# A change to a kernel

A Trainium2 kernel in raw Bass. Each change is traced through the code before it is run; then its result is given, and at the end why.

## The inputs

From the reference program:

~~~python
D_MODEL = 1024
BATCH = 1
SEQ = 256
DEPTH = 1
DEC_BATCH = 8
DEC_SEQ = 1
PAST_LEN = 2048
PAGE_SIZE = 128
GDN_HEADS = 4
GDN_DK = 128
GDN_DV = 128
CONV_WIDTH = 4
GDN_CHUNK = 64
MLA_HEADS = 4
MLA_NOPE = 128
MLA_ROPE = 64
MLA_V = 128
MLA_Q_RANK = 384
MLA_KV_RANK = 256
ROPE_THETA = 10000.0
Q_BLOCK = 128
MLA_SCALE = (MLA_NOPE + MLA_ROPE) ** -0.5
MEM_TOKENS = 256
X_HEADS = 4
X_HEAD_DIM = D_MODEL // X_HEADS
N_EXPERTS = 32
TOP_K = 4
D_FF = D_MODEL
SWIGLU_LIMIT = 7.0
SWIGLU_ALPHA = 1.702
NORM_EPS = 1e-6
GDN_QK_W = GDN_HEADS * GDN_DK
GDN_V_W = GDN_HEADS * GDN_DV
CONV_CH = 2 * GDN_QK_W + GDN_V_W
MLA_OUT_W = MLA_HEADS * MLA_V
MIX_WIDTH = GDN_V_W + MLA_OUT_W
IN_SPLITS = (CONV_CH, GDN_V_W, GDN_HEADS, GDN_HEADS, MLA_Q_RANK, MLA_KV_RANK, MLA_ROPE)
IN_COLS = CONV_CH + GDN_V_W + 2 * GDN_HEADS + MLA_Q_RANK + MLA_KV_RANK + MLA_ROPE
kernel_name = 'hybrid_gdn_mla_xmem_moe_step'
~~~

The reference program's inputs, by name, type and shape:

~~~text
x_prompt: float32 [1, 256, 1024]
x_sample: float32 [8, 1, 1024]
state_gdn: float32 [1, 8, 4, 128, 128]
state_conv: float32 [1, 8, 3, 1536]
cache_latent: float32 [160, 1, 128, 256]
cache_krope: float32 [160, 1, 128, 64]
page_table: int32 [8, 16]
cache_mem_k: float32 [1, 8, 256, 4, 256]
cache_mem_v: float32 [1, 8, 256, 4, 256]
mem_prompt: float32 [1, 256, 1024]
norm_mix: float32 [1, 1024]
w_in: float32 [1, 1024, 2760]
conv_w: float32 [1, 4, 1536]
a_log: float32 [1, 4]
dt_bias: float32 [1, 4]
gdn_norm: float32 [1, 128]
q_norm: float32 [1, 384]
w_uq: float32 [1, 384, 4, 192]
kv_norm: float32 [1, 256]
w_uk: float32 [1, 256, 4, 128]
w_uv: float32 [1, 256, 4, 128]
w_out: float32 [1, 1024, 1024]
norm_x: float32 [1, 1024]
mem_norm: float32 [1, 1024]
w_xq: float32 [1, 1024, 1024]
w_xk: float32 [1, 1024, 1024]
w_xv: float32 [1, 1024, 1024]
w_xo: float32 [1, 1024, 1024]
norm_ffn: float32 [1, 1024]
w_router: float32 [1, 1024, 32]
b_router: float32 [1, 32]
w_e1: float32 [1, 32, 1024, 2048]
b_e1: float32 [1, 32, 2048]
w_e2: float32 [1, 32, 1024, 1024]
b_e2: float32 [1, 32, 1024]
norm_final: float32 [1024]
~~~

## The kernel

This version passes the check below. Parts that the changes do not touch are left out, as marked.

~~~python
import numpy as np
import concourse.bass as bass
from concourse import mybir
F32 = mybir.dt.float32
BF16 = mybir.dt.bfloat16
I32 = mybir.dt.int32
ALU = mybir.AluOpType
ACT = mybir.ActivationFunctionType
AX = mybir.AxisListType.X
P = 128
D = 1024
KD = D // P
# ... lines 13 to 15 left out
ROWS = (P, P, DEC)
H = 4
CHUNK = 64
# ... lines 19 to 35 left out
LEVELS = 6
C_ID, C_ONE, C_TRI, C_BLK, C_LVL = 0, 128, 256, 384, 512
C_BEF = C_LVL + LEVELS * P
# ... lines 39 to 47 left out
C_ALL = C_HEAD + H
ARENA = 45680
CACHED = (PAST // P) * (KVR + ROPE)
AT_WIN, AT_HEADS, AT_HIST = 0, 22528, 44032
V_CONV, V_MIX, V_MEM, V_X, V_FFN, V_Q, V_GDN, V_ALL = 0, 48, 56, 64, 72, 80, 83, 84
def constants():
    r = np.arange(P)
    row, col = r[:, None], r[None, :]
# ... lines 56 to 58 left out
    same = row // CHUNK == col // CHUNK
    c[:, C_TRI:C_TRI + P] = (row <= col) & same
    c[:, C_BLK:C_BLK + P] = same
    for m in range(LEVELS):
        c[:, C_LVL + m * P:C_LVL + (m + 1) * P] = (row < col) & ((row ^ col) >> m == 1)
# ... lines 64 to 66 left out
    c[:, C_CH2:C_CH2 + 2] = row // CHUNK == np.arange(2)[None, :]
    for g in range(2):
        c[:, C_SEQ + g * P:C_SEQ + (g + 1) * P] = row == 4 * g + col // 32
    half = ROPE // 2
# ... lines 71 to 84 left out
    def link(self, eng, ins):
        self.n += 1
        ins.then_inc(self.sem, 1)
        eng.wait_ge(self.sem, self.n)
class Arena:
    def __init__(self, tensor, at):
        self.tensor, self.at = tensor, at
# ... lines 92 to 104 left out
def rep1(ap, shape):
    return ap.unsqueeze(1).broadcast_to(shape)
def cols(t):
    return slice(t * P, t * P + ROWS[t])
def build(nc, x_prompt, x_sample, state_gdn, state_conv, cache_latent, cache_krope, page_table,
# ... lines 110 to 126 left out
    cst = keep("cst", [P, C_ALL])
# ... lines 128 to 132 left out
    ps = nc.alloc_psum_tensor("ps", [P, 8, 512], F32)
    def c_(at, n=P, rows=P):
        return cst[0:rows, at:at + n]
    ident = c_(C_ID)
    dve_chain, act_chain, pool_chain = (Chain(sem(n, True)) for n in ("dve_steps", "act_steps", "pool_steps"))
# ... lines 138 to 152 left out
    def norm_steps(tag, src, tiles, gain_at, ready, ready_at, at, dst=None, kept=None, banks=range(8)):
# ... lines 154 to 160 left out
        def squares(act):
# ... lines 162 to 165 left out
            nc.scalar.copy(small[:, 3:4], small[:, 3:4]).then_inc(squared, 1)
            act.wait_ge(varied, 1)
            nc.scalar.activation(small[:, 4:4 + n], small[:, 4:4 + n], ACT.Sqrt).then_inc(rooted, 1)
        def factors(dve):
# ... lines 170 to 172 left out
            dve_chain.link(dve, nc.vector.reciprocal(small[:, 8:8 + n], small[:, 4:4 + n]))
        def scale(dve, i):
            t, place = tiles[i], i % 2 if kept is None else i
            if i >= 2 and kept is None:
                dve.wait_ge(turned, 2 * (i - 1))
            nc.vector.tensor_scalar(xs[0:ROWS[t], place, :], src[0:ROWS[t], t, :], small[0:ROWS[t], 8 + t:9 + t], None, ALU.mult).then_inc(scaled, 1)
        def turn(pe, i):
            r, place = ROWS[tiles[i]], i % 2 if kept is None else i
            pe.wait_ge(scaled, i + 1)
            for j in range(2):
                if 2 * i + j >= nb:
                    pe.wait_ge(emptied, 2 * i + j - nb + 1)
                for k in range(4):
                    last = pe.transpose(ps[:, banks[(2 * i + j) % nb], k * P:k * P + r],
                                        xs[0:r, place, (4 * j + k) * P:(4 * j + k + 1) * P], c_(C_ID, r, r))
# ... lines 188 to 225 left out
    row = heads.take([P, TOK])
# ... lines 227 to 301 left out
    KV_BANKS = ((2, 7), (0, 1))
    SC_BANKS = (4, 5, 6, 3)
    LAT_BANKS = ((0, 1), (2, 7))
    def lat_bank(t, i, a, r):
        if t < 2:
            return ps[:, LAT_BANKS[t][i], a:a + r]
        return ps[:, 5, 256 * i + a // 4:256 * i + a // 4 + r]
    def lat_out(t, i, n, r):
        if t < 2:
            return ps[:, LAT_BANKS[t][i], 0:n * P].rearrange("p (k n) -> p k n", k=n)
        return ps[:, 5, 256 * i:256 * i + 32 * n].rearrange("p (k n) -> p k n", k=n)[:, :, 0:r]
    mx = small[:, 30:38]
    ap = {n: sem("att_" + n) for n in ("scored", "max", "exp", "probs", "turned", "pt_ready", "out")}
    def rope(dve, dst, src, tmp, cos, sin):
        half = ROPE // 2
        x1, x2 = (src[..., 0:half], src[..., half:ROPE])
        o1, o2 = (dst[..., 0:half], dst[..., half:ROPE])
        nc.vector.tensor_tensor(o1, x1, cos, ALU.mult)
        dve_chain.link(dve, nc.vector.tensor_tensor(tmp, x2, sin, ALU.mult))
        nc.vector.tensor_tensor(o1, o1, tmp, ALU.subtract)
        dve_chain.link(dve, nc.vector.tensor_tensor(o2, x2, cos, ALU.mult))
        dve_chain.link(dve, nc.vector.tensor_tensor(tmp, x1, sin, ALU.mult))
        return nc.vector.tensor_tensor(o2, o2, tmp, ALU.add)
    TILES = PAST // P
    cached = Arena(arena, 0)
    lat_slots, kr_slots = [], []
    for _ in range(2):
        lat_slots.append(cached.take([P, TILES, KVR]))
        kr_slots.append(cached.take([P, TILES, ROPE]))
    lat_slots.append(Arena(arena, AT_LATENT).take([P, TILES, KVR]))
    kr_slots.append(Arena(arena, AT_SLOTS + 10 * 1024).take([P, TILES, ROPE]))
    NSLOT = len(lat_slots)
    seq_loaded = [sem(f"sequence_slot{i}_loaded", True) for i in range(NSLOT)]
    lat_rows = cache_latent.rearrange("n l (r s) d -> (n l r) (s d)", r=P // NPAGE)
    kr_rows = cache_krope.rearrange("n l (r s) d -> (n l r) (s d)", r=P // NPAGE)
    def load_sequence(pool, b):
        for slots, rows in ((lat_slots, lat_rows), (kr_slots, kr_rows)):
            pool.indirect_dma_start(slots[b % NSLOT].rearrange("p i n -> p (i n)"), None, rows,
                                    bass.IndirectOffsetOnAxis(ap=idx[:, b:b + 1].bitcast(mybir.dt.uint32), axis=0)).then_inc(seq_loaded[b % NSLOT], 16)
    cos3 = cst[:, C_COS:C_COS + NT * 32].rearrange("p (t n) -> p t n", t=NT)
    sin3 = cst[:, C_SIN:C_SIN + NT * 32].rearrange("p (t n) -> p t n", t=NT)
    G_CUM, G_TOT, G_CH, G_SMP, G_BSMP, G_LEFT = 0, 8, 16, 32, 64, 96
# ... lines 344 to 355 stand in the diff
    g1 = {n: sem("gdn_" + n) for n in (
        "squared", "summed", "added", "rooted", "inverted", "neg_abs", "exp", "plus1", "ln", "gates", "sums", "sums_read",
        "exp_sums", "rows_exp", "rows_made", "rows_off", "row_min", "dec_exp", "betas", "betas_read", "turned", "turned_read",
        "products")}
    with nc.Block() as block:
        @block.sync
        def _(sp):
            for t in range(2):
                sp.dma_start(res[:, t, :], x_prompt[0, t * P:(t + 1) * P, :]).then_inc(tile_loaded[t], 16)
            sp.dma_start(res[0:DEC, 2, :], x_sample[:, 0, :]).then_inc(tile_loaded[2], 16)
            for k in range(KD):
                sp.dma_start(win[:, k, :], w_in[0, k * P:(k + 1) * P, :]).then_inc(w_in_loaded[k], 16)
            sp.dma_start(hist, state_conv[0].rearrange("b j c -> (b j) c")).then_inc(hist_loaded, 16)
            sp.dma_start(cst[:, P:C_ALL], const_f32[:, P:C_ALL]).then_inc(const_loaded, 16)
            sp.wait_ge(hist_moved, 1)
            sp.dma_start(pgi, page_table.rearrange("b j -> j b"), allow_slow_non_contiguous=True).then_inc(ml["pages"], 16)
            sp.dma_start(kvn[:, :], kv_norm[0].partition_broadcast(P)).then_inc(ml["kvn_loaded"], 16)
            sp.dma_start(alog[:, :], a_log[0].partition_broadcast(P)).then_inc(decay_loaded, 16)
            sp.dma_start(dtb[:, :], dt_bias[0].partition_broadcast(P)).then_inc(decay_loaded, 16)
            sp.dma_start(uq, w_uq[0].rearrange("(k p) h n -> p k h n", p=P)).then_inc(ml["uq_loaded"], 16)
            store(sp, conv_sample[0, :, 0:2, :], state_conv[0, :, 1:3, :])
            sp.wait_ge(tail_moved, 3)
            store(sp, conv_prompt[0, 0], tail[0:3, :])
            store(sp, conv_sample[0, :, 2, :], tail[3:3 + DEC, :])
            sp.wait_ge(ml["lat_ready"], NT)
            store(sp, lat_prompt[0, 0].rearrange("(t p) n -> p t n", p=P), rest[:, 0:2, CKV0:CKV0 + KVR])
            store(sp, lat_sample[:, 0, 0, :], rest[0:DEC, 2, CKV0:CKV0 + KVR])
            store(sp, kr_prompt[0, 0].rearrange("(t p) n -> p t n", p=P), kr[:, 0:2, :])
            store(sp, kr_sample[:, 0, 0, :], kr[0:DEC, 2, :])
            sp.wait_ge(rest_proj, 7)
            sp.dma_start(uk, w_uk[0].rearrange("(k p) h n -> p k h n", p=P)).then_inc(ml["w_loaded"], 16)
            sp.dma_start(uv, w_uv[0].rearrange("(k p) h n -> p k h n", p=P)).then_inc(ml["w_loaded"], 16)
            sp.wait_ge(stored, n_stored[0])
        @block.gpsimd
        def _(pool):
            pool.wait_ge(ml["idx"], 1)
            pool.wait_ge(rest_proj, 7)
            load_sequence(pool, 0)
        @block.tensor
        def _(pe):
            pe.wait_ge(ident_loaded, 16)
            pe.wait_ge(gain_loaded, 16)
            pe.transpose(ps[:, 5, 0:KD], gain_row[:, :], c_(C_ID, KD, KD)).then_inc(gain_turned, 1)
            for t in range(2):
                pe.wait_ge(tile_loaded[t], 16)
                for j in range(2):
                    for k in range(4):
                        last = pe.transpose(ps[:, 2 * t + j, k * P:(k + 1) * P], res[:, t, (4 * j + k) * P:(4 * j + k + 1) * P], ident)
# ... lines 404 to 444 left out
            def rest_part(n, ks):
                t, (a, b), bank = REST_ORDER[n]
                for k in ks:
                    last = pe.matmul(ps[:, bank, 0:b - a], xnT[:, k, cols(t)], win[:, k, CONV + a:CONV + b],
# ... lines 449 to 456 left out
            for j in range(3):
                for c in range(4):
                    last = pe.transpose(ps[0:3 + DEC, j, c * P:(c + 1) * P], raw[:, 4 * j + c, :], ident)
# ... lines 460 to 529 left out
            for t in range(2):
                for h in range(H):
                    last = pe.matmul(ps[:, (6, 3)[t], h * P:(h + 1) * P], beta_k[:, 4 * t + h:4 * t + h + 1].broadcast_to([P, P]), ident, start=True, stop=True)
# ... lines 533 to 540 left out
            for t in range(2):
                if t == 1:
                    pe.wait_ge(ml["k_moved"], H)
                for h in range(H):
                    pe.transpose(ps[:, KV_BANKS[t][0], h * P:(h + 1) * P], qkv[:, H + h, cols(t)], ident)
                for h in range(H):
                    last = pe.transpose(ps[:, KV_BANKS[t][1], h * P:(h + 1) * P], qkv[:, 2 * H + h, cols(t)], ident)
# ... lines 548 to 565 left out
            for h in range(H):
                for k in range(2):
                    last = pe.transpose(ps[:, 4 + h // 2, (2 * (h % 2) + k) * P:(2 * (h % 2) + k + 1) * P], uk[:, k, h, :], ident)
# ... lines 569 to 577 left out
            for h in range(H):
# ... lines 579 to 586 left out
                for j in range(3):
                    last = pe.transpose(ps[:, SC_BANKS[h], j * P:(j + 1) * P], sc[:, h, j * P:(j + 1) * P], ident)
                last.then_inc(ap["turned"], 1)
            for h in range(H):
                pe.wait_ge(ap["pt_ready"], h + 1)
                bank = SC_BANKS[h]
                pe.matmul(ps[:, bank, 0:P], vtok[:, 0, h * P:(h + 1) * P], pT[:, h, 0:P], start=True, stop=True)
                pe.matmul(ps[:, bank, P:SEQ], vtok[:, 0, h * P:(h + 1) * P], pT[:, h, P:SEQ], start=True, stop=False)
                pe.matmul(ps[:, bank, P:SEQ], vtok[:, 1, h * P:(h + 1) * P], pT[:, h, SEQ:384], start=False, stop=True).then_inc(ap["out"], 1)
        @block.vector
        def _(dve):
            link = lambda ins: dve_chain.link(dve, ins)
# ... lines 599 to 665 left out
            link(nc.vector.tensor_tensor(a3, rest[:, :, A0:A0 + H], rep1(dtb[:, :], [P, NT, H]), ALU.add))
# ... lines 667 to 708 left out
            link(nc.vector.scalar_tensor_tensor(g, gw[:, 5, :].rearrange("p (t h) -> p t h", h=H), -1.0,
                                                rep1(alog[:, :], [P, NT, H]), ALU.mult, ALU.mult))
            link(nc.vector.tensor_copy(own16[:, 0:H], gw[0:DEC, 6, 2 * H:3 * H]))
            nc.vector.tensor_tensor(g_chunk, rep(gw[:, 6, 0:2 * H], [P, 2 * H, 2]), rep1(c_(C_CH2, 2), [P, 2 * H, 2]), ALU.mult)
            nc.vector.tensor_tensor(diag16, rep(own16, [DEC, 4 * H, DEC]), rep1(c_(C_ID, DEC, DEC), [DEC, 4 * H, DEC]), ALU.mult).then_inc(g1["gates"], 1)
# ... lines 714 to 720 left out
            link(nc.vector.tensor_tensor(gsb[:, G_LEFT:G_LEFT + 8], gsb[:, G_TOT:G_TOT + 8], gsb[:, 0:8], ALU.subtract))
            nc.vector.tensor_copy(small[:, 62:63], gsb[:, 0:1]).then_inc(g1["sums_read"], 1)
            for t in range(2):
                dve.wait_ge(g1["rows_exp"], t + 1)
                last = nc.vector.tensor_tensor(decT[:, t], ps[:, (6, 3)[t], :].rearrange("p (h n) -> p h n", h=H),
                                               rep(gsb[:, 4 * t:4 * t + 4], [P, H, P]), ALU.subtract)
            dve_chain.link(dve, last)
# ... lines 728 to 730 left out
            for t in range(NT):
# ... lines 732 to 734 left out
                link(rope(dve, qr[0:r, t, :].rearrange("p (h n) -> p h n", h=H), rows_, rt[0:r, t], rep1(cos3[0:r, t, :], [r, H, 32]),
                          rep1(sin3[0:r, t, :], [r, H, 32])))
# ... lines 737 to 746 left out
                    last = nc.vector.scalar_tensor_tensor(decT[:, t, h], decT[:, t, h], rk[:, t, H + h:H + h + 1], c_(C_TRI), ALU.mult, ALU.mult)
            link(last)
            for t in range(2):
                dve.wait_ge(g1["betas"], t + 1)
                nc.vector.tensor_tensor(LT[:, t], decT[:, t], ps[:, (6, 3)[t], :].rearrange("p (h n) -> p h n", h=H), ALU.mult).then_inc(g1["betas_read"], 1)
            for t in range(2):
                dve.wait_ge(g1["turned"], t + 1)
                kt, vt = (ps[:, bank, :].rearrange("p (h n) -> p h n", h=H) for bank in KV_BANKS[t])
                nc.vector.tensor_tensor(kbe[:, t], kt, rep(gw[:, 0, 4 * t:4 * t + 4], [P, H, P]), ALU.mult)
                nc.vector.tensor_tensor(kd[:, t], kt, rep(left_k[:, 4 * t:4 * t + 4], [P, H, P]), ALU.mult)
                nc.vector.tensor_tensor(vb[:, t], vt, rep(gw[:, 7, 4 * t:4 * t + 4], [P, H, P]), ALU.mult).then_inc(g1["turned_read"], 1)
            dve.wait_ge(ml["qr_moved"], NT)
            nc.vector.tensor_copy(qrp[0:ROPE, 0, :, 0:H].rearrange("p b h -> p h b"), qrT[0:ROPE, :, SEQ:TOK])
            nc.vector.tensor_copy(qrp[ROPE:P, 1, :, 0:H].rearrange("p b h -> p h b"), qrT[0:ROPE, :, SEQ:TOK])
            def negative_max(h):
                dve.wait_ge(ap["scored"], h + 1)
                for a in (0, SEQ):
                    nc.vector.tensor_tensor(sc[:, h, a:a + P], ps[:, SC_BANKS[h], a:a + P], c_(C_CAUS), ALU.add)
                link(nc.vector.tensor_copy(sc[:, h, P:SEQ], ps[:, SC_BANKS[h], P:SEQ]))
                m = mx[:, 2 * h:2 * h + 2]
                nc.vector.tensor_reduce(m[:, 0:1], sc[:, h, 0:P], AX, ALU.max)
                link(nc.vector.tensor_reduce(m[:, 1:2], sc[:, h, P:384], AX, ALU.max))
                nc.vector.tensor_scalar(m, m, -MLA_SCALE, None, ALU.mult).then_inc(ap["max"], 1)
            def scaled(h):
                dve.wait_ge(ap["exp"], h + 1)
                total = small[:, 38 + 2 * h:40 + 2 * h]
                link(nc.vector.reciprocal(total, total))
                nc.vector.tensor_scalar(sc[:, h, 0:P], sc[:, h, 0:P], total[:, 0:1], None, ALU.mult)
                nc.vector.tensor_scalar(sc[:, h, P:384], sc[:, h, P:384], total[:, 1:2], None, ALU.mult).then_inc(ap["probs"], 1)
            for h in range(H):
                negative_max(h)
            scaled(0)
            dve.wait_ge(ml["ql_made"], 1)
            for k in range(2):
                last = nc.vector.tensor_copy(qlp[:, k, :, 0:H].rearrange("p b h -> p h b"), ps[:, 6, k * 32:k * 32 + 32].rearrange("p (h b) -> p h b", h=H))
            last.then_inc(ml["ql_ready"], 1)
            for h in range(1, H):
                scaled(h)
            dve.wait_ge(ml["snew"], 1)
            nc.vector.tensor_tensor(snew, ps[0:DEC, 3, 0:DEC * H].rearrange("p (b h) -> p b h", b=DEC), rep(c_(C_ID, DEC, DEC), [DEC, DEC, H]), ALU.mult).then_inc(ml["snew_read"], 1)
            for t in range(2):
                dve.wait_ge(g1["products"], t + 1)
# ... lines 789 to 796 stand in the diff
            act.dma_start(gain_row[:, :], norm_mix[0].rearrange("(k p) -> k p", p=P)).then_inc(gain_loaded, 16)
            for at, v, n in ((V_MIX, norm_mix, KD), (V_MEM, mem_norm, KD), (V_X, norm_x, KD),
                             (V_FFN, norm_ffn, KD), (V_Q, q_norm, 3), (V_GDN, gdn_norm, 1)):
                act.dma_start(vrow[at:at + n, :], v[0].rearrange("(k p) -> k p", p=P)).then_inc(vec_loaded, 16)
            act.dma_start(vrow[V_CONV:V_MIX, :], conv_w[0].rearrange("j (c p) -> (j c) p", p=P)).then_inc(vec_loaded, 16)
            act.wait_ge(small_cleared, 1)
            act_chain.link(act, nc.scalar.activation(small[:, 49:50], small[:, 48:49], ACT.Sqrt))
            for t in range(NT):
                act.wait_ge(tile_loaded[t], 16)
                act_chain.link(act, nc.scalar.activation(junk_x[0:ROWS[t], :], res[0:ROWS[t], t, :], ACT.Square, accum_out=small[0:ROWS[t], t:t + 1]))
            nc.scalar.activation(small[:, 4:4 + NT], small[:, 0:NT], ACT.Sqrt, scale=1.0 / D, bias=small[:, 48:49]).then_inc(x_rooted, 1)
            act.wait_ge(x_factors, 1)
            act.wait_ge(rest_cleared, 1)
            act.wait_ge(rest_proj, 1)
            for j in range(4):
                last = nc.scalar.activation(rest[0:DEC, 2, QUARTER * j:QUARTER * (j + 1)], ps[32 * j:32 * j + DEC, 7, 0:QUARTER], ACT.Copy,
                                            scale=small[32 * j:32 * j + DEC, 11:12])
            last.then_inc(rest_moved, 1)
            def rest_out(n):
                t, (a, b), bank = REST_ORDER[n]
                act.wait_ge(rest_proj, n + 2)
                nc.scalar.activation(rest[:, t, a:b], ps[:, bank, 0:b - a], ACT.Copy, scale=small[:, 8 + t:9 + t]).then_inc(rest_moved, 1)
            def latent_squares(t):
                for at, n, a in ((CQ0, QR, 12), (CKV0, KVR, 15)):
                    act_chain.link(act, nc.scalar.activation(junk[:, 0:n], rest[:, t, at:at + n], ACT.Square, accum_out=small[:, a + t:a + t + 1]))
            rest_out(0)
            rest_out(1)
            act.wait_ge(rest_moved, 3)
            latent_squares(2)
            latent_squares(0)
            act.wait_ge(conv_done, 1)
            nc.scalar.activation(sig, qkv[:, :, :], ACT.Sigmoid).then_inc(sig_done, 1)
            rest_out(2)
            rest_out(3)
            act.wait_ge(qk_ready, 1)
            nc.scalar.activation(sq[:, :, :], qkv[:, 0:2 * H, :], ACT.Square).then_inc(g1["squared"], 1)
            act.wait_ge(rest_moved, 5)
            latent_squares(1)
            nc.scalar.copy(small[:, 60:61], small[:, 59:60]).then_inc(ml["squared"], 1)
            act.wait_ge(ml["var"], 1)
            nc.scalar.activation(small[:, 18:24], small[:, 18:24], ACT.Sqrt).then_inc(ml["root"], 1)
            rest_out(4)
# ... lines 839 to 854 left out
            def nope_out(h):
                act.wait_ge(ml["proj"], h + 1)
                nc.scalar.copy(qnT[:, h, :], ps[:, h % 2, 0:TOK]).then_inc(ml["proj_moved"], 1)
# ... lines 858 to 861 left out
            for t in range(NT):
                r = ROWS[t]
                act.wait_ge(ml["qr_turned"], t + 1)
                nc.scalar.copy(qrT[0:ROPE, :, cols(t)], ps[0:ROPE, QR_BANKS[t], :].rearrange("p (h n) -> p h n", h=H)[:, :, 0:r]).then_inc(ml["qr_moved"], 1)
            for h in range(H):
                act.wait_ge(ml["k_made"], h + 1)
                nc.scalar.copy(knT[:, h, :], ps[:, h % 2, 0:SEQ]).then_inc(ml["k_moved"], 1)
            for t in range(2):
                act.wait_ge(ml["v_made"], t + 1)
                nc.scalar.copy(vtok[:, t, :], ps[:, 4 + t, :]).then_inc(ml["v_moved"], 1)
            def exps(h):
                act.wait_ge(ap["max"], h + 1)
                for i, (a, b) in enumerate(((0, P), (P, 384))):
# ... lines 875 to 880 left out
            for i in range(2):
                act.wait_ge(ml["uk_turned"], i + 1)
                nc.scalar.copy(ukT[:, 2 * i:2 * i + 2, :].rearrange("p h n -> p (h n)"), ps[:, 4 + i, :]).then_inc(ml["uk_moved"], 1)
            exps(2)
            exps(3)
            for h in range(H):
                act.wait_ge(ap["turned"], h + 1)
                nc.scalar.copy(pT[:, h, :], ps[:, SC_BANKS[h], 0:384]).then_inc(ap["pt_ready"], 1)
            for h in range(H):
                act.wait_ge(ap["out"], h + 1)
                nc.scalar.copy(yT[:, H + h, 0:SEQ], ps[:, SC_BANKS[h], 0:SEQ])
# ... lines 892 to 895 left out
    def sampled_pe(pe, k):
        b, m = k // 4, k % 4
        def turn(p):
# ... lines 899 to 902 left out
            for j in range(2):
                pe.transpose(ps[:, 5, j * P:(j + 1) * P], lat[:, tile, j * P:(j + 1) * P], ident)
            pe.transpose(ps[:, 5, 2 * P:3 * P], krc[:, tile:tile + 2, :].rearrange("p i n -> p (i n)"), ident).then_inc(sa["even_turned"], 1)
            if n > 0:
                pe.wait_ge(sa["odd_moved"], n)
            for j in range(2):
                last = pe.transpose(ps[:, 6, j * P:(j + 1) * P], lat[:, tile + 1, j * P:(j + 1) * P], ident)
# ... lines 910 to 932 left out
        if b > 0 and m == 1:
# ... lines 934 to 936 left out
            for j in range(4):
                last = pe.transpose(ps[:, 4, j * P:(j + 1) * P], Pb[:, j * P:(j + 1) * P], ident)
# ... lines 939 to 948 left out
    def sampled_dve(dve, k):
        b, m = k // 4, k % 4
        if b > 0 and m == 1:
            dve.wait_ge(sa["scored"], 4 * b)
            dve_chain.link(dve, nc.vector.tensor_reduce(lmax[:, b - 1:b], ps[:, 7, :], AX, ALU.max))
# ... lines 954 to 962 left out
    def sampled_act(act, k):
        b, m = k // 4, k % 4
        def even(p):
            act.wait_ge(sa["even_turned"], 2 * k + p + 1)
            if k >= 2:
                act.wait_ge(sa["scored"], k - 1)
            nc.scalar.copy(KT[:, k % 2, p, 0:3 * P], ps[:, 5, 0:3 * P]).then_inc(sa["even_moved"], 1)
        if b < DEC:
            even(0)
        if b > 0 and m == 1:
            act.wait_ge(sa["max"], b)
            if b > 1:
                act.wait_ge(sa["p_turned"], b - 1)
            nc.scalar.activation(Pb[:, :], ps[:, 7, :], ACT.Exp, bias=nmax[:, b - 1:b], scale=MLA_SCALE,
                                 accum_out=lsum[:, b - 1:b]).then_inc(sa["exp"], 1)
        if b < DEC:
            even(1)
        if b > 0 and m == 3:
            act.wait_ge(sa["pv_done"], b)
            nc.scalar.copy(acc[:, b - 1, :], ps[:, 4, 0:KVR]).then_inc(sa["acc_moved"], 1)
    def sampled_pool(pool, k):
        b, m = k // 4, k % 4
        if 0 < b <= DEC - NSLOT and m == 2:
            pool.wait_ge(sa["pv_done"], b)
            load_sequence(pool, b - 1 + NSLOT)
    AFTER_Y, AFTER_Z = 1, 1
    STEP_SCAN = (AFTER_Y + AFTER_Z) * (LEVELS - 1)
    PER_CHUNK = 2
    PER_HEAD = 2
    STEP_HEAD = STEP_SCAN + 2 * PER_CHUNK * (SEQ // CHUNK)
    STEP_REST = STEP_HEAD + 2 + PER_HEAD * H
    assert STEP_REST <= STEPS
    def level_steps(m, after_z):
        k = (AFTER_Y + AFTER_Z) * (m - 1)
        return range(k + AFTER_Y, k + AFTER_Y + AFTER_Z) if after_z else range(k, k + AFTER_Y)
    def head_steps(h):
        k = STEP_HEAD + 2 + PER_HEAD * h
        return range(k, k + PER_HEAD)
    def chunk_steps(i, second):
        k = STEP_SCAN + PER_CHUNK * (2 * i + second)
        return range(k, k + PER_CHUNK)
    x_turned, x_ready = sem("inv_turned"), sem("inv_x_ready")
    c_ready, y_made, y_moved, z_made = sem("inv_c_ready"), sem("inv_y_made"), sem("inv_y_moved"), sem("inv_z_made")
    uw_made = sem("uw_made")
# ... lines 1007 to 1028 stand in the diff
            for padded, x in ((kz, k_s), (qz, q_s)):
                dve_chain.link(dve, nc.vector.memset(padded, 0.0))
                nc.vector.tensor_copy(padded.rearrange("p h b n -> p h (b n)")[:, :, 0:DEC * DEC:DEC + 1], x)
            nc.vector.tensor_tensor(qk, q_s, k_s, ALU.mult)
            for t in range(2):
                dve.wait_ge(uw_made, t + 1)
                nc.vector.tensor_copy(u[:, t], ps[:, t, :].rearrange("p (h n) -> p h n", h=H))
                nc.vector.tensor_copy(wT[:, t], ps[:, 2 + t, :].rearrange("p (h n) -> p h n", h=H))
        @block.scalar
        def _(act):
            for m in range(1, LEVELS):
                for t in range(2):
# ... lines 1041 to 1047 stand in the diff
        @block.sync
        def _(sp):
            sp.dma_start(st[:, :, :], state_gdn[0].rearrange("b h k v -> k (b h) v")).then_inc(state_loaded, 16)
        @block.gpsimd
        def _(pool):
            for b in range(1, NSLOT):
                load_sequence(pool, b)
            for k in range(STEP_SCAN):
# ... lines 1056 to 1064 stand in the diff
                    if m > 1:
# ... lines 1066 to 1089 stand in the diff
    with nc.Block() as block:
        @block.scalar
        def _(act):
            for k in range(STEP_SCAN, STEP_HEAD):
                sampled_act(act, k)
        @block.gpsimd
        def _(pool):
            for k in range(STEP_SCAN, STEP_HEAD):
                sampled_pool(pool, k)
        @block.vector
        def _(dve):
            for i in range(NC):
                t, r = i // 2, CHUNK * (i % 2)
                rows = slice(r, r + CHUNK)
                if i == 0:
                    nc.vector.tensor_copy(vnew[rows, t], u[rows, t]).then_inc(v_ready, 1)
                else:
                    dve.wait_ge(seen, i)
                    nc.vector.tensor_tensor(vnew[rows, t], u[rows, t], ps[rows, 0, :].rearrange("p (h n) -> p h n", h=H), ALU.subtract).then_inc(v_ready, 1)
                for k in chunk_steps(i, 0):
                    sampled_dve(dve, k)
                dve.wait_ge(add_made, i + 1)
                for h in range(H):
                    made = ps[:, 1, h * P:(h + 1) * P]
                    a = G_CH + 2 * (4 * t + h) + i % 2
                    if i == 0:
                        last = nc.vector.tensor_copy(S[:, h, :], made)
                    else:
                        last = nc.vector.scalar_tensor_tensor(S[:, h, :], S[:, h, :], eg[:, a:a + 1], made, ALU.mult, ALU.add)
                last.then_inc(s_ready, 1)
                for k in chunk_steps(i, 1):
                    sampled_dve(dve, k)
        @block.tensor
        def _(pe):
            for i in range(NC):
                t, r = i // 2, CHUNK * (i % 2)
                rows = slice(r, r + CHUNK)
                if i > 0:
                    pe.wait_ge(s_ready, i)
                    for h in range(H):
                        last = pe.matmul(ps[rows, 0, h * P:(h + 1) * P], wT[:, t, h, rows], S[:, h, :], start=True, stop=True)
                    last.then_inc(seen, 1)
                for k in chunk_steps(i, 0):
# ... lines 1133 to 1151 left out
    def load_w_out(sp, half):
        k = slice(4 * half, 4 * half + 4)
        sp.dma_start(wout[:, k], w_out[0, 512 * half:512 * (half + 1)].rearrange("(k p) n -> p k n", p=P)).then_inc(wout_loaded, 16)
    gn = {n: sem("gnorm_" + n) for n in ("sig", "var", "root", "ready", "turned")}
    place = Arena(arena, AT_HEADS)
    osq, sig = place.take([P, NT * H, P]), place.take([P, NT, H * P])
    o3 = otok[:, :, :, :].rearrange("p t h n -> p (t h) n")
    sm = {n: sem("smp_" + n) for n in ("seen", "read", "outer", "updated")}
    with nc.Block() as block:
# ... lines 1161 to 1187 left out
        def _(dve):
            link = lambda ins: dve_chain.link(dve, ins)
# ... lines 1190 to 1201 left out
            nc.vector.tensor_tensor(delta, rep1(drow, [P, DEC, P]), rep(own_row, [P, DEC, P]), ALU.mult)
# ... lines 1203 to 1236 left out
        def _(pe):
            for i, a in ((1, 0), (2, P)):
                for h in range(H):
                    pe.matmul(ps[32 * h:32 * h + DEC, 1, a:a + P], qkv[:, i * H + h, SEQ:TOK], ident, start=True, stop=True, tile_position=(0, 32 * h))
# ... lines 1241 to 1252 left out
            for h in range(H):
                if h >= 2:
                    pe.wait_ge(sm["updated"], h - 1)
                rows = slice(32 * h, 32 * h + DEC)
# ... lines 1257 to 1270 left out
    place = Arena(arena, AT_HEADS)
    m8 = place.take([DEC, 4, 32])
    l8 = place.take([DEC, 4, 32])
    own, top, tot = (place.take([DEC, H]) for _ in range(3))
    coef8 = place.take([DEC, 4, 32])
    part = place.take([DEC, 4, H])
    ownm = place.take([DEC, DEC, H])
    csel = place.take([P, DEC, H])
    oLT = place.take([P, 2, DEC, H])
    def join_products(pe, stage):
        if stage == 0:
            pe.transpose(ps[0:DEC, 7, 0:P], lmax, ident)
            pe.transpose(ps[0:DEC, 7, P:2 * P], lsum, ident).then_inc(jn["turned"], 1)
# ... lines 1284 to 1307 left out
    def join_weights(dve):
        link = lambda ins: dve_chain.link(dve, ins)
# ... lines 1310 to 1316 left out
        nc.vector.tensor_tensor(part, m8[:, :, 0:H], rep1(top, [DEC, 4, H]), ALU.subtract)
        nc.vector.tensor_tensor(own, own, top, ALU.subtract).then_inc(jn["max"], 1)
# ... lines 1319 to 1324 left out
        nc.vector.tensor_tensor(coef8[:, :, 0:H], part, rep1(tot, [DEC, 4, H]), ALU.mult)
        nc.vector.tensor_tensor(ownm, rep1(own, [DEC, DEC, H]), rep(c_(C_ID, DEC, DEC), [DEC, DEC, H]), ALU.mult).then_inc(jn["coef"], 1)
# ... lines 1327 to 1329 left out
        nc.vector.tensor_tensor(csel, csel, rep1(c_(C_HEAD, H), [P, DEC, H]), ALU.mult).then_inc(jn["ready"], 1)
# ... lines 1331 to 1336 left out
    def no_more(engine, stage=None):
        pass
    def add_projection(tag, src, w, loaded, at, sync, vector, tensor=no_more, scalar=no_more):
# ... lines 1340 to 1424 left out
    with nc.Block() as block:
# ... lines 1426 to 1435 left out
        def _(pe):
# ... lines 1437 to 1450 left out
            for j in range(4):
                for k in range(2):
                    for t in range(2):
                        b = 2 * j + k
                        last = pe.transpose(ps[:, 2 + j, (2 * k + t) * P:(2 * k + t + 1) * P], mk[:, t, b * P:(b + 1) * P], ident)
# ... lines 1456 to 1496 left out
    with nc.Block() as block:
# ... lines 1498 to 1502 left out
        def _(pe):
# ... lines 1504 to 1516 left out
            for h in range(H):
                pe.wait_ge(cx["probs"], h + 1)
                for q in range(2):
                    for s in range(2):
                        last = pe.transpose(ps[:, h, s * SEQ + q * P:s * SEQ + (q + 1) * P], scx[:, 2 * h + q, s * P:(s + 1) * P], ident)
# ... lines 1522 to 1530 left out
        def _(act):
            act.wait_ge(stored, keys_stored[0])
            for c in range(KD):
                act.wait_ge(cx["q_made"], c + 1)
                nc.scalar.copy(qxT[:, c, :], ps[:, c % 4, 0:TOK]).then_inc(cx["q_moved"], 1)
# ... lines 1536 to 1542 left out
        def _(dve):
            link = lambda ins: dve_chain.link(dve, ins)
# ... lines 1545 to 1567 left out
    PAIRS = NE // 2
# ... lines 1569 to 1645 left out
    with nc.Block() as block:
# ... lines 1647 to 1694 left out
        def _(pe):
# ... lines 1696 to 1704 left out
            def expert_bias(it, a, banks):
                mine = pick[:, bass.ds(pe.snap((it % PAIRS) * P), P)] if type(it) is not int else pick[:, 0:P]
                for i, bank in enumerate(banks):
                    pe.matmul(ps[:, bank, :], mine, b1[:, a + i * 512:a + (i + 1) * 512], start=True, stop=True)
# ... lines 1709 to 1731 left out
            def output(it):
                pe.wait_ge(lp["act"], it + 1)
                for k in range(KD):
                    last = pe.transpose(ps[:, 6 + k // 4, (k % 4) * P:(k % 4 + 1) * P], lin[:, k * P:(k + 1) * P], ident)
# ... lines 1736 to 1764 left out
            def turn_keys(m):
# ... lines 1766 to 1771 left out
                for k in range(KD):
                    last = pe.transpose(ps[:, 2 * (m % 2) + k // 4, (k % 4) * P:(k % 4 + 1) * P], Kx[:, n % G, s, k * P:(k + 1) * P], ident)
# ... lines 1774 to 1782 left out
            def project(t, n, bank, steps):
                for k in steps:
                    last = pe.matmul(ps[:, bank, :], oxT[:, k, cols(t)], wxo[:, k, n * 512:(n + 1) * 512], start=(k == 0), stop=(k == KD - 1))
                if KD - 1 in steps:
                    last.then_inc(mo["made"], 1)
            def turn(t, half, bank):
                for k in range(4):
                    last = pe.transpose(ps[:, bank, k * P:(k + 1) * P], res[:, t, (4 * half + k) * P:(4 * half + k + 1) * P], ident)
                last.then_inc(mo["turned"], 1)
            def logits(t, bank, steps):
                for k in steps:
                    last = pe.matmul(ps[0:ROWS[t], bank, 0:NE], xT[:, k, cols(t)], wr[:, k, :], start=(k == 0), stop=(k == KD - 1))
                if KD - 1 in steps:
                    last.then_inc(mo["logits"], 1)
            def positions(t, bank, before):
                r = ROWS[t]
                for i, j in enumerate(before):
                    pe.matmul(ps[0:r, bank, 64:64 + NE], c_(C_ONE, r), sel[:, j, :], start=(i == 0), stop=False)
                pe.matmul(ps[0:r, bank, 64:64 + NE], c_(C_BEF, r, r), sel[0:r, t, :], start=not before, stop=True).then_inc(mo["pos"], 1)
# ... lines 1802 to 1811 left out
            for s in range(2):
                last = pe.transpose(ps[:, 5, s * P:(s + 1) * P], pS[:, s * P:(s + 1) * P], ident)
# ... lines 1814 to 1831 left out
            for g in range(2):
                pe.wait_ge(sx["o_moved_act"], g + 1)
                pe.wait_ge(sx["o_moved_dve"], g + 1)
                for k in range(KD):
                    last = pe.transpose(ps[:, (6, 2)[g] + k // 4, (k % 4) * P:(k % 4 + 1) * P], outs[g][:, k // 4, (k % 4) * P:(k % 4 + 1) * P], ident)
# ... lines 1837 to 1868 left out
            for i, j in enumerate((0, 2)):
                pe.matmul(ps[:, 4, 64:64 + NE], c_(C_ONE), sel[:, j, :], start=(i == 0), stop=False)
            for i, j in enumerate((0, 2)):
# ... lines 1872 to 1894 left out
            def last_turn(half):
                pe.wait_ge(fn["act"], half + 1)
                for k in range(4):
                    last = pe.transpose(ps[:, 6 + half, k * P:(k + 1) * P], lin[:, (4 * half + k) * P:(4 * half + k + 1) * P], ident)
# ... lines 1899 to 1938 left out
        def _(act):
            def pair(it):
                act.wait_ge(lp["gt_turned"], it + 1)
                nc.scalar.copy(gT[:, 0:2, :], ps[:, 4, 0:2 * P].rearrange("p (t n) -> p t n", t=2))
                nc.scalar.copy(gT[:, 2, 0:DEC], ps[:, 4, 2 * P:2 * P + DEC]).then_inc(lp["gt_ready"], 1)
# ... lines 1944 to 1946 left out
                nc.scalar.copy(aT[:, 0:4, :].rearrange("p k n -> p (k n)"), ps[:, 6, :]).then_inc(lp["a_act"], 1)
                wait_y(act, it)
                nc.scalar.copy(ye[:, 0:512], ps[:, 4, :]).then_inc(lp["y_act"], 1)
# ... lines 1950 to 1957 left out
            def cast_part(t, i, a=0, b=D):
                return nc.scalar.copy(x_part(t, i)[:, a:b], left[t][:, a:b])
            for m in range(2 * DEC):
# ... lines 1961 to 1964 left out
                nc.scalar.copy(KTx[:, n % 2, 0:4, (m % 2) * P:(m % 2 + 1) * P], ps[:, 2 * (m % 2), :].rearrange("p (k n) -> p k n", k=4)).then_inc(sx["moved_act"], 1)
# ... lines 1966 to 1970 left out
            nc.scalar.copy(b1[:, :], bias[:, :]).then_inc(mo["bias_cast"], 1)
            act.wait_ge(mo["bias_left"], 1)
            nc.scalar.copy(b1[NE:2 * NE, :], bias[NE:2 * NE, :])
            nc.scalar.copy(b1[2 * NE:3 * NE, :], bias[2 * NE:3 * NE, :]).then_inc(mo["bias_cast"], 1)
# ... lines 1975 to 1978 left out
            nc.scalar.copy(outs[0][:, 0], ps[:, 6, :]).then_inc(sx["o_moved_act"], 1)
            act.wait_ge(mo["bias_left"], 2)
            nc.scalar.copy(b1[2 * NE:3 * NE, :], bias[2 * NE:3 * NE, :]).then_inc(mo["bias_ready"], 1)
            act.wait_ge(sx["out"], 2)
            nc.scalar.copy(outs[1][:, 0], ps[:, 2, :]).then_inc(sx["o_moved_act"], 1)
# ... lines 1984 to 1998 left out
            nc.scalar.copy(middle, left_s).then_inc(mo["part"], 1)
# ... lines 2000 to 2020 left out
            for j in range(4):
                last = nc.scalar.copy(resq[32 * j:32 * j + DEC, :], res[0:DEC, 2, j * D // 4:(j + 1) * D // 4])
# ... lines 2023 to 2029 left out
            nc.scalar.copy(gT[:, 0:2, :], ps[:, 4, 0:2 * P].rearrange("p (t n) -> p t n", t=2))
            nc.scalar.copy(gT[:, 2, 0:DEC], ps[:, 4, 2 * P:2 * P + DEC]).then_inc(lp["gt_ready"], 1)
# ... lines 2032 to 2034 left out
            nc.scalar.copy(aT[:, 0:4, :].rearrange("p k n -> p (k n)"), ps[:, 6, :]).then_inc(fn["a_act"], 1)
# ... lines 2036 to 2039 left out
            nc.scalar.copy(ye[:, 0:512], ps[:, 4, :]).then_inc(lp["y_act"], 1)
# ... lines 2041 to 2046 left out
            for j in range(4):
                last = nc.scalar.copy(res[0:DEC, 2, j * D // 4:(j + 1) * D // 4], resq[32 * j:32 * j + DEC, :])
# ... lines 2049 to 2061 left out
        def _(pool):
            def take_off(t, part, a=0, b=D):
                nc.gpsimd.tensor_tensor(left[t][:, a:b], left[t][:, a:b], part[:, a:b], ALU.subtract).then_inc(mo["left"], 1)
# ... lines 2065 to 2075 left out
            nc.gpsimd.tensor_tensor(bias[:, :], bias[:, :], b1[:, :], ALU.subtract).then_inc(mo["bias_left"], 1)
            pool.wait_ge(mo["bias_cast"], 2)
            nc.gpsimd.tensor_tensor(bias[2 * NE:3 * NE, :], bias[2 * NE:3 * NE, :], b1[2 * NE:3 * NE, :], ALU.subtract).then_inc(mo["bias_left"], 1)
# ... lines 2079 to 2091 left out
        def _(dve):
            link = lambda ins: dve_chain.link(dve, ins)
            def join(t, n, bank):
                r = res[:, t, n * 512:(n + 1) * 512]
                nc.vector.tensor_tensor(r, r, ps[:, bank, :], ALU.add).then_inc(mo["joined"], 1)
            def take_out(t, half, bank):
                nc.vector.tensor_copy(xT[:, 4 * half:4 * half + 4, cols(t)], ps[:, bank, :].rearrange("p (k n) -> p k n", k=4)).then_inc(mo["moved"], 1)
# ... lines 2099 to 2102 left out
            def choose(t, bank):
                r = ROWS[t]
                link(nc.vector.scalar_tensor_tensor(LG[0:r, t, 0:NE], ps[0:r, bank, 0:NE], stat[0:r, 9 + t:10 + t], br[0:r, :], ALU.mult, ALU.add))
# ... lines 2106 to 2110 left out
            def place_in(t, bank):
                r = ROWS[t]
                first = slot[0:r, t, 0:NE]
                return nc.vector.scalar_tensor_tensor(first, ps[0:r, bank, 64:64 + NE], 1.0, sel[0:r, t, :], ALU.add, ALU.mult)
# ... lines 2115 to 2224 left out
            def tables(done):
                for x in range(2):
                    for t in range(NT):
                        q = ROWS[t] if t < 2 else QROWS
                        io = c_(C_IOTA, SLOTS, q)
                        place, mine = bass.ds(done * 2 + x, 1), bass.ds((done % PAIRS) * 2 + x, 1)
                        last = nc.vector.tensor_scalar(picked[0:q, t, 64 * x:64 * x + 64], io, slot[0:q, t, place], None, ALU.is_equal)
                        if x == 1 and t == NT - 1:
                            last.then_inc(lp["picked"], 1)
                        last = nc.vector.tensor_scalar(gated[0:q, t, 64 * x:64 * x + 64], io, slot[0:q, t, place], gate[0:q, t, mine], ALU.is_equal, ALU.mult)
# ... lines 2235 to 2286 left out
            last_step = lambda ins: dve_chain.link(dve, ins)
            nc.vector.memset(small[:, 7:8], 1.0)
            nc.vector.memset(small[:, 14:15], EPS)
            for half in range(2):
# ... lines 2291 to 2295 left out
                h = slice(512 * half, 512 * half + 512)
# ... lines 2297 to 2331 left out
def kernel(**inputs):
# ... lines 2333 to 2339 left out
    args += [nc.dram_tensor(f"out_{i}", s, F32, kind="ExternalOutput").ap() for i, s in enumerate(OUTPUTS)]
# ... lines 2341 to 2343 left out
~~~

## The check

Each version is built for the chip and then run in the instruction-level simulator with its race detector on. The run must end, and the outputs must be finite and agree with the reference within bounds. A version can fail by a data race, a semaphore race, a deadlock, NaN or inf, wrong values, a read of memory that it has not written, or a refusal by the build. The simulator fills memory that was never written with NaN and refuses most reads of bytes that still belong to an earlier tile.

## Change 1, to the kernel above

~~~diff
--- before.py
+++ after.py
@@ -344,12 +344,19 @@
     slots = Arena(arena, AT_SLOTS)
     decT, X, CT, qTe, iT, kd, LT, kbe, vb, XT = (slots.take([P, 2, H, P]) for _ in range(10))
     Y, u, vnew, wT = decT, decT, X, CT
+    def own_blocks(whole):
+        return whole.rearrange("p t h n -> p (t h n)")[:, 0:2 * H * CHUNK].rearrange("p (t h n) -> p t h n", t=2, h=H)
+    Xc, CTc, XTc, Yc = (own_blocks(whole) for whole in (X, CT, XT, Y))
+    HALVES = (slice(0, CHUNK), slice(CHUNK, P))
     for_sample = Arena(arena, AT_SLOTS)
     kz, qz = (keepers.take([P, H, DEC, DEC]) for _ in range(2))
     qk = keepers.take([P, H, DEC])
     delta = for_sample.take([P, DEC, P])
-    def level(m):
-        return rep1(c_(C_LVL + m * P), [P, H, P])
+    def level_part(dve, m, t):
+        for half in HALVES:
+            mask = cst[half, C_LVL + m * P + half.start:C_LVL + m * P + half.stop]
+            last = nc.vector.tensor_tensor(CTc[half, t], LT[half, t, :, half], rep1(mask, [CHUNK, H, CHUNK]), ALU.mult)
+        return last
     g, beta = gw[:, 6, :].rearrange("p (t h) -> p t h", h=H), gw[:, 7, :].rearrange("p (t h) -> p t h", h=H)
     state_loaded = sem("state_loaded", True)
     decay_loaded = sem("decay_loaded")
@@ -789,8 +796,9 @@
                 kk, qk = (ps[:, bank, :].rearrange("p (h n) -> p h n", h=H) for bank in KV_BANKS[t])
                 link(nc.vector.tensor_tensor(LT[:, t], LT[:, t], kk, ALU.mult))
                 nc.vector.tensor_tensor(iT[:, t], decT[:, t], qk, ALU.mult)
-                link(nc.vector.tensor_tensor(CT[:, t], LT[:, t], level(0), ALU.mult))
-                nc.vector.tensor_tensor(XT[:, t], rep1(ident, [P, H, P]), CT[:, t], ALU.subtract)
+                link(level_part(dve, 0, t))
+                for half in HALVES:
+                    nc.vector.tensor_tensor(XTc[half, t], rep1(ident[half, half], [CHUNK, H, CHUNK]), CTc[half, t], ALU.subtract)
         @block.scalar
         def _(act):
             act.dma_start(cst[:, 0:P], const_f32[:, 0:P]).then_inc(ident_loaded, 16)
@@ -1007,22 +1015,23 @@
     with nc.Block() as block:
         @block.vector
         def _(dve):
+            of_heads = lambda bank: ps[:, bank, 0:H * CHUNK].rearrange("p (h n) -> p h n", h=H)
             for t in range(2):
-                dve_chain.link(dve, nc.vector.tensor_tensor(CT[:, t], LT[:, t], level(1), ALU.mult))
+                dve_chain.link(dve, level_part(dve, 1, t))
                 dve.wait_ge(x_turned, t + 1)
-                nc.vector.tensor_copy(X[:, t], ps[:, 2 + t, :].rearrange("p (h n) -> p h n", h=H)).then_inc(x_ready, 1)
+                nc.vector.tensor_copy(Xc[:, t], of_heads(2 + t)).then_inc(x_ready, 1)
             for m in range(1, LEVELS):
                 if m + 1 < LEVELS:
                     for t in range(2):
                         dve.wait_ge(y_made, 2 * (m - 1) + t + 1)
-                        nc.vector.tensor_tensor(CT[:, t], LT[:, t], level(m + 1), ALU.mult).then_inc(c_ready, 1)
+                        level_part(dve, m + 1, t).then_inc(c_ready, 1)
                 for k in level_steps(m, False):
                     sampled_dve(dve, k)
                 for t in range(2):
                     dve.wait_ge(z_made, 2 * (m - 1) + t + 1)
                     if m + 1 < LEVELS:
-                        nc.vector.tensor_tensor(X[:, t], X[:, t], ps[:, t, :].rearrange("p (h n) -> p h n", h=H), ALU.subtract)
-                    nc.vector.tensor_tensor(XT[:, t], XT[:, t], ps[:, 2 + t, :].rearrange("p (h n) -> p h n", h=H), ALU.subtract).then_inc(x_ready, 1)
+                        nc.vector.tensor_tensor(Xc[:, t], Xc[:, t], of_heads(t), ALU.subtract)
+                    nc.vector.tensor_tensor(XTc[:, t], XTc[:, t], of_heads(2 + t), ALU.subtract).then_inc(x_ready, 1)
                 for k in level_steps(m, True):
                     sampled_dve(dve, k)
             q_s, k_s = (qkv[:, i * H:(i + 1) * H, SEQ:TOK] for i in range(2))
@@ -1041,7 +1050,7 @@
                     act.wait_ge(y_made, 2 * (m - 1) + t + 1)
                     if m > 1:
                         act.wait_ge(z_made, 2 * (m - 2) + t + 1)
-                    nc.scalar.copy(Y[:, t], ps[:, t, :].rearrange("p (h n) -> p h n", h=H)).then_inc(y_moved, 1)
+                    nc.scalar.copy(Yc[:, t], ps[:, t, 0:H * CHUNK].rearrange("p (h n) -> p h n", h=H)).then_inc(y_moved, 1)
                 for after_z in (False, True):
                     for k in level_steps(m, after_z):
                         sampled_act(act, k)
@@ -1056,9 +1065,12 @@
                 sampled_pool(pool, k)
         @block.tensor
         def _(pe):
+            def block_of(bank, h, half):
+                return ps[half, bank, h * CHUNK:(h + 1) * CHUNK]
             for t in range(2):
                 for h in range(H):
-                    last = pe.transpose(ps[:, 2 + t, h * P:(h + 1) * P], XT[:, t, h, :], ident)
+                    for half in HALVES:
+                        last = pe.matmul(block_of(2 + t, h, half), XTc[half, t, h, :], ident[half, half], start=True, stop=True)
                 last.then_inc(x_turned, 1)
             for m in range(1, LEVELS):
                 for t in range(2):
@@ -1066,24 +1078,29 @@
                         pe.wait_ge(c_ready, 2 * (m - 2) + t + 1)
                     pe.wait_ge(x_ready, 2 * (m - 1) + t + 1)
                     for h in range(H):
-                        last = pe.matmul(ps[:, t, h * P:(h + 1) * P], CT[:, t, h, :], X[:, t, h, :], start=True, stop=True)
+                        for half in HALVES:
+                            last = pe.matmul(block_of(t, h, half), CTc[half, t, h, :], Xc[half, t, h, :], start=True, stop=True)
                     last.then_inc(y_made, 1)
                 for k in level_steps(m, False):
                     sampled_pe(pe, k)
                 for t in range(2):
                     pe.wait_ge(y_moved, 2 * (m - 1) + t + 1)
                     for h in range(H):
-                        if m + 1 < LEVELS:
-                            pe.matmul(ps[:, t, h * P:(h + 1) * P], XT[:, t, h, :], Y[:, t, h, :], start=True, stop=True)
-                        last = pe.matmul(ps[:, 2 + t, h * P:(h + 1) * P], Y[:, t, h, :], XT[:, t, h, :], start=True, stop=True)
+                        for half in HALVES:
+                            if m + 1 < LEVELS:
+                                pe.matmul(block_of(t, h, half), XTc[half, t, h, :], Yc[half, t, h, :], start=True, stop=True)
+                            last = pe.matmul(block_of(2 + t, h, half), Yc[half, t, h, :], XTc[half, t, h, :], start=True, stop=True)
                     last.then_inc(z_made, 1)
                 for k in level_steps(m, True):
                     sampled_pe(pe, k)
             for t in range(2):
                 pe.wait_ge(x_ready, 2 * (LEVELS - 1) + t + 1)
                 for h in range(H):
-                    pe.matmul(ps[:, t, h * P:(h + 1) * P], XT[:, t, h, :], vb[:, t, h, :], start=True, stop=True)
-                    last = pe.matmul(ps[:, 2 + t, h * P:(h + 1) * P], kbe[:, t, h, :], XT[:, t, h, :], start=True, stop=True)
+                    for half in HALVES:
+                        pe.matmul(ps[half, t, h * P:(h + 1) * P], XTc[half, t, h, :], vb[half, t, h, :], start=True, stop=True)
+                for h in range(H):
+                    for half in HALVES:
+                        last = pe.matmul(ps[:, 2 + t, h * P + half.start:h * P + half.stop], kbe[half, t, h, :], XTc[half, t, h, :], start=True, stop=True)
                 last.then_inc(uw_made, 1)
     NC = SEQ // CHUNK
     seen, v_ready, add_made, s_ready = (sem(n) for n in ("scan_seen", "scan_v_ready", "scan_add_made", "scan_s_ready"))
~~~

### Trace

1. The hunks in order:
 - Setup: `own_blocks` makes `[P, 2, H, 64]` views `Xc, CTc, XTc, Yc` over the first 512 floats of X, CT, XT and Y. `level_part` replaces `level`.
 - First block, vector: level 0 and the first XT go into compact views.
 - Second block, vector: level 1 goes into a compact view; the X copy and the updates read 256 columns of banks 0 to 3.
 - Scalar: the Y copy reads 256 columns of bank t.
 - Tensor: a transpose becomes matmuls by `ident[half, half]`. The y and z products become 64x64 products, and the last u and w products have K=64.
 - Semaphores x_turned, x_ready, y_made, c_ready, y_moved, z_made and uw_made keep their counts.

2. Does dropping the off-diagonal blocks lose values? The mask is `(row < col) & ((row ^ col) >> m == 1)` with m from 0 to 5. The largest allowed `row ^ col` is 63, so row and column lie in one 64-chunk. `XT = ident - CT` is then block diagonal, and so are all products. For half 1, m=2, the mask slice is columns C_LVL+256+64 to C_LVL+256+128, rows 64 to 127: the right diagonal block. `LT[half, t, :, half]` is `[64, 4, 64]`, matching the mask broadcast. Nothing is lost.

3. Shapes and bytes of the views. `whole` flattens to 1024 floats. The slice `0:512` splits as t=2, h=4, n=64. `Xc[:, 0]` is floats 0 to 255 and `Xc[:, 1]` is 256 to 511. These are disjoint from each other and inside one slot, so no growth in space occurs. A changed fact is that t=1's compact data now lies in the area of full t=0.

4. That overlap matters where a full name is written: `Y, u, vnew, wT = decT, decT, X, CT`. Can `u[:, 0]` (floats 0 to 511 of decT) overwrite `Yc[:, 1]` still being read? The last reader of `Yc[:, 1]` is z for m=5, t=1, which raises z_made to 10. The vector queue waits for `2*(5-1)+1+1 = 10` before its last XTc update, and only later writes u. Closed.
 `wT[:, 0]` covers `CTc[:, 0]` and `CTc[:, 1]`. Their last reads are the y products of m=5, before y_made 10. The scalar copy and z follow from that, and the vector queue passed z_made 10. Closed.
 `vnew` overlies X and is first written in the next block. XT has no full alias, so the final products for t=1 may read `XTc[:, 1]` while u and wT of t=0 are copied.

5. Does Yc overwrite live decT? The last printed read of decT is `iT[:, t] = decT * qk` in the first block. Yc is first written in the second block, after y_made. Within the first block, `CTc` and `XTc` overlap neither decT nor LT.

6. The same-engine dependency in `level_part`: two instructions, only the second linked. `XTc[half 0]` reads what the first wrote. The Trainium skill's ScalarE/VectorE queues are strict FIFO, and its VectorE page says a semaphore or one intervening vector operation removes the stale read. The first write has both: the second half's instruction and the wait on it. The same holds for c_ready and x_ready, which sit on the last instruction. `CTc[half, t]` for half 1 is covered by the link itself.
 Input quadrants: LT and the mask both start at partition 0, or both at 64. Ident and CTc do likewise.

7. First trip, m=1. PE writes bank 2 with eight products for t=0, `out = XTc.T @ I`, which is X. x_turned becomes 1. The vector engine copies `of_heads(2)`, 256 columns on 128 partitions: all written, four heads times two halves. x_ready becomes 1. PE waits for `x_ready >= 1`, and the level 1 CTc was linked before that copy. The y product writes bank 0 columns 0 to 255, and y_made becomes 1. The scalar copy waits for that and reads only those columns. y_moved becomes 1 and z writes banks 0 and 2. The vector engine waits for z_made 1 before reading both, and raises x_ready to 3.

8. Middle trip, m=3. c_ready wait is `2*1+t+1`: 3 and 4. Level 2 gave increments 1 and 2, level 3 gives 3 and 4. x_ready wait is 5 and 6: two from the copy, then two for each of m=1 and m=2. The scalar waits for z_made 3 and 4 before overwriting Yc. Last trip, m=5: c_ready wait 7 and 8, given by m=4's `level_part(dve, 5, t)`. No level 6 is formed. Banks 0 and 1 get no z product, matching the skipped X update. The final products wait for x_ready 11 and 12, given by m=5's updates. Counts agree and no increment was added.

9. Algebra. Y is `CTc.T @ Xc`. The X correction is `XTc.T @ Yc`, and the XT correction is `Yc.T @ XTc`, each per half. These are the old operands restricted to their blocks. For u, out rows in the half are the sum over the same half of `XT[k,i] vb[k,:]`: shape `[64, 128]`, into `ps[half, t, h*P:(h+1)*P]`. For w, `kbe[half]` is lhsT `[64, 128]` and `XTc[half]` is `[64, 64]`. The output has 128 partitions at columns `h*P + half`. Both halves together fill 512 columns, so the full copies to u and wT read only written data.

10. Legality. Each new matmul has both SBUF operands at the same start, 0 or 64, with K=64. Outputs start at 0 or 64, or at 0 with 128 partitions. The Trainium skill on TensorE allows row and column starts at 0, 32, 64 and 96, matched to the operands' start partitions. Output widths are 64 or 128 fp32, within one bank. How `pe.matmul` infers row position 64 is not printed. Column position 64 is already inferred for `ps[rows, 0, ...]`.

11. Accumulation bits. Every new product has `start=True, stop=True`. A start clears bits, not data, over the bank's quadrants. No group stays open, so neighbouring heads and halves keep their values.

12. Bank conflicts inside TensorE. In y and z, half 0 writes partitions 0 to 63 and half 1 writes 64 to 127 of one bank. These are different quadrants. The w products differ: row tile 0 and row tile 64 both write all four quadrants of bank 2+t back to back, with no wait between. The Trainium skill's PSUM page says two TensorE writes from different row tiles into one bank and quadrant at once raise a collision on silicon. Their bytes are disjoint, and the TensorE page has matmuls starting and completing in program order. Whether the simulator reports this as a conflict is not settled by the printed lines. It remains a real risk.

13. Conflicts across engines. The scalar engine reads bank t only between y_made and y_moved. PE next writes bank t after y_moved. The vector engine reads banks t and 2+t between z_made and x_ready. PE meanwhile works on the other t, or on sampled banks 4 to 7. The last u/w products of t=1 use banks 1 and 3 while the vector engine reads 0 and 2. Closed.

14. Weighing: data flow, counts, aliases and coverage all close. The riskiest new aliasing is full `u[:, 0]` over `Yc[:, 1]`, closed by `dve.wait_ge(z_made, 2 * (m - 1) + t + 1)`. The one open fault is the w products' row tiles sharing bank 2+t; it would appear as a bank conflict if modelled. The forecast is that the simulator orders TensorE writes in queue order and the version passes.

Verdict before the run: it passes the check (chance of passing: 66 in 100).

### Result

The version failed with a data race.

~~~text
PsumBankConflict: PSUM bank conflict (core 0): PE WRITE(ps) and the earlier PE WRITE(ps) both use PSUM bank 2, partitions 0-31, and nothing orders them: the earlier instruction is PE instruction #909 and engine PE is only synchronized with PE instructions through #879. PSUM collision: two Tensor Engine matmuls from different row tiles (stationary operands at SBUF partitions 0 and 64, tiling mode 64x128) write the same PSUM bank quadrant (partitions 0-127 and 0-127) without ordering. The PE array runs different row tiles of one tiling mode concurrently; on trn2 this is NRT error 1004 (PSUM_COLLISION) at 4 or more fp32 columns per matmul and silently wrong sums at 1-2 columns.
Prior Instruction I-2098 :  PE Matmult out=[dt.float32@ps_set+1024:[[4096, 128], [1, 64]]] in=[dt.float32@arena_set+19456:[[45680, 64], [1, 64]], dt.float32@arena_set+17408:[[45680, 64], [1, 128]]] start_tensor_calc=True stop_tensor_calc=True tile_size=(64, 128) tile_position=(0, 0) 
Current Instruction I-2099 :  PE Matmult out=[dt.float32@ps_set+1088:[[4096, 128], [1, 64]]] in=[dt.float32@arena_set+2942976:[[45680, 64], [1, 64]], dt.float32@arena_set+2940928:[[45680, 64], [1, 128]]] start_tensor_calc=True stop_tensor_calc=True tile_size=(64, 128) tile_position=(64, 0) 
~~~

## Trying a fix

Step 12 found it: the two w products, I-2098 and I-2099, have stationary `kbe[half, t, h, :]` at partitions 0 and 64, tile positions (0, 0) and (64, 0), and both write bank 2 across partitions 0-127. Each row tile needs its own bank.

~~~diff
--- before.py
+++ after.py
@@ -1041,7 +1041,8 @@
             nc.vector.tensor_tensor(qk, q_s, k_s, ALU.mult)
             for t in range(2):
-                dve.wait_ge(uw_made, t + 1)
+                dve.wait_ge(uw_made, 2)
                 nc.vector.tensor_copy(u[:, t], ps[:, t, :].rearrange("p (h n) -> p h n", h=H))
-                nc.vector.tensor_copy(wT[:, t], ps[:, 2 + t, :].rearrange("p (h n) -> p h n", h=H))
+                for half in HALVES:
+                    nc.vector.tensor_copy(wT[:, t, :, half], ps[:, 2 + half.start // CHUNK, t * H * CHUNK:(t + 1) * H * CHUNK].rearrange("p (h n) -> p h n", h=H))
         @block.scalar
         def _(act):
@@ -1095,5 +1096,5 @@
                     sampled_pe(pe, k)
             for t in range(2):
-                pe.wait_ge(x_ready, 2 * (LEVELS - 1) + t + 1)
+                pe.wait_ge(x_ready, 2 * LEVELS)
                 for h in range(H):
                     for half in HALVES:
@@ -1101,5 +1102,5 @@
                 for h in range(H):
                     for half in HALVES:
-                        last = pe.matmul(ps[:, 2 + t, h * P + half.start:h * P + half.stop], kbe[half, t, h, :], XTc[half, t, h, :], start=True, stop=True)
+                        last = pe.matmul(ps[:, 2 + half.start // CHUNK, (t * H + h) * CHUNK:(t * H + h + 1) * CHUNK], kbe[half, t, h, :], XTc[half, t, h, :], start=True, stop=True)
                 last.then_inc(uw_made, 1)
     NC = SEQ // CHUNK
~~~

Row tile 0 now writes w only to bank 2 and row tile 64 only to bank 3; both values of t fill 512 columns of each. Waiting for x_ready 12 protects the last reads of both banks, and uw_made 2 keeps the copies behind every product. Counts stay the same. The u, y and z products keep each row tile in its own quadrants. A later fault hidden by this stop is the remaining risk, and a small one. Chance of passing: 86 in 100.

The patched version passed the check.

The run confirms that one bank per row tile, with both waits raised, clears the conflict; the patched version was not run on a chip. It does not show that each row tile needs its own bank, as the try puts it: a wait that orders the two row tiles' writes would also meet the rule. The patch cures the fault and keeps the compact blocks. It gives up an overlap: the u products of t=0 need only x_ready 11, and the copy of `u[:, 0]` needs only t=0's u products, yet both now wait for t=1 as well.

## Why change 1 failed

The rule goes by bank and quadrant: two TensorE writes from different row tiles of one tiling mode may not meet in one bank and quadrant without an order between them. Disjoint columns and queue order do not supply it. The message states this, and so does the Trainium skill's PSUM page. Before the change each w product was a single K=128 matmul with a 128-row stationary operand, so no second row tile existed to run beside it.

A chip would be harmed: the PSUM page measured error 1004 at 4 or more fp32 columns for such pairs, and these have 64.

The trace in hindsight. Step 12 found the exact pair and the exact rule, then left it as "not settled". Step 14 turned that into "the simulator orders TensorE writes in queue order", which nothing printed supports. Program-order completion, quoted as a counterweight in step 12, does not stop the tiles from running together. The diff showed `kbe[half, ...]` starting at 0 and then 64, output `ps[:, 2 + t, ...]` both times, and no wait between. The check fails a version for a data race, and two TensorE writes from different row tiles of one tiling mode to one bank and quadrant with no order between them are reported as one, so that was enough to forecast a failure.

Step 13's "Closed" covers only pairs of different engines. It rested on t=0 and t=1 using different banks, which holds for the failing version; in the patched version both share banks 2 and 3 for w, so the raised waits are needed there. Step 12's separation of the y and z products by quadrant stands, and the same holds for the u products.

To carry over. When TensorE products of one tiling mode use different row tiles, as when a K=128 matmul is split into K=64 products at SBUF partitions 0 and 64, check that the row tiles write different PSUM banks or different quadrants, or are ordered by a wait or an explicit drain, since disjoint columns and queue order do not separate them.
